# A change to a kernel

A Trainium2 kernel in Tile for eight cores. Each change is traced through the code before it is run; then its result is given, and at the end why.

## The inputs

From the reference program:

~~~python
D_MODEL = 1024
BATCH = 1
SEQ = 1024
DEPTH = 1
SSD_EXPAND = 2
SSD_D_INNER = SSD_EXPAND * D_MODEL
SSD_HEAD_DIM = 64
SSD_N_HEADS = SSD_D_INNER // SSD_HEAD_DIM
SSD_N_GROUPS = 4
SSD_HEADS_PER_GROUP = SSD_N_HEADS // SSD_N_GROUPS
SSD_D_STATE = 128
SSD_CONV_WIDTH = 4
SSD_CHUNK = 128
SSD_CONV_DIM = SSD_D_INNER + 2 * SSD_N_GROUPS * SSD_D_STATE
DT_MIN = 1e-3
DT_MAX = 1e-1
SC_WIDTH = D_MODEL
SC_CONV_WIDTH = 3
N_BRANCHES = 2
D_FF = 2816
FFN_CONV_WIDTH = 3
EPS = 1e-6
IN_SPLIT_SIZES = (SSD_D_INNER, SSD_CONV_DIM, SSD_N_HEADS,
                  SC_WIDTH, SC_WIDTH, SC_WIDTH, N_BRANCHES * D_MODEL)
D_IN_PROJ = sum(IN_SPLIT_SIZES)
kernel_name = "hybrid_ssd_shortconv_adaln_block"
~~~

The reference program's inputs, by name, type and shape, before any split over the cores:

~~~text
x: bfloat16 [1, 1024, 1024]
c: bfloat16 [1, 1024]
ada_w: bfloat16 [1, 1024, 6144]
ada_b: bfloat16 [1, 6144]
mix_pre_g: bfloat16 [1, 1024]
mix_post_g: bfloat16 [1, 1024]
w_in: bfloat16 [1, 1024, 10272]
ssd_conv_w: bfloat16 [1, 4, 3072]
ssd_conv_b: bfloat16 [1, 3072]
ssd_dt_bias: bfloat16 [1, 32]
ssd_a_log: bfloat16 [1, 32]
ssd_d: bfloat16 [1, 32]
ssd_norm_g: bfloat16 [1, 2048]
w_ssd_out: bfloat16 [1, 2048, 1024]
sc_conv_w: bfloat16 [1, 3, 1024]
w_sc_out: bfloat16 [1, 1024, 1024]
w_o: bfloat16 [1, 1024, 1024]
ffn_pre_g: bfloat16 [1, 1024]
ffn_post_g: bfloat16 [1, 1024]
w_up: bfloat16 [1, 1024, 5632]
ffn_conv_w: bfloat16 [1, 3, 5632]
ffn_conv_b: bfloat16 [1, 5632]
w_down: bfloat16 [1, 2816, 1024]
~~~

## The kernel

This version passes the check below. Lines that stand in the diff are not repeated here, as marked.

~~~python
import concourse.bass as bass
import concourse.tile as tile
from concourse import mybir
from contextlib import ExitStack
G = [list(range(8))]
BF = mybir.dt.bfloat16
F32 = mybir.dt.float32
AL = mybir.AluOpType
AF = mybir.ActivationFunctionType
MESH = ("core_a", "core_b", "hbm")
EPS = 1e-6
SYNC = mybir.DependencyInfo(mybir.DependencyClass.Sync, mybir.DependencyReason.DATA)
def input_shard_spec():
    return {"ada_w": (None, MESH, None), "c": (None, MESH)}
def kernel(tc, ins, outs):
    with ExitStack() as st:
        _body(tc, ins, outs, st)
def _body(tc, ins, outs, st):
    nc = tc.nc
# ... lines 20 to 25 stand in the diff
            inc = cc.remote_dma_broadcast_einops(dst, src, remote_sem=cc.sems[0], **{kind: pat})
            cc.wait_inc(cc.sems[0], inc, acquire=[dst])
    x_in, w_in = ins["x"][0], ins["w_in"][0]
    loads = []
    def load(out, in_, depth=4):
        d = nc.sync.dma_start(out=out, in_=in_)
        if len(loads) >= depth:
            tc.add_manual_dep(d.ins, loads[-depth].ins.name, SYNC, reason="bounded load queue")
        loads.append(d)
# ... lines 35 to 41 stand in the diff
    def mm():
        return psm.tile([128, 512], F32, name="mm")
    OB, OC, OX, OZ, OSB, OSC, OSH, OG, OD = 0, 128, 256, 512, 768, 896, 1024, 1152, 1408
# ... lines 45 to 53 stand in the diff
    load(adaw[:, 0:1024], ins["ada_w"][0, :, 0:1024])
    load(adaw[:, 1024:2048], ins["ada_w"][0, :, 1024:2048])
    rows = ea.tile([96, 128], BF, name="rows")
    rowS = ea.tile([5, 512], BF, name="rowS")
    rowC = ea.tile([3, 128], BF, name="rowC")
    rowF = ea.tile([4, 704], BF, name="rowF")
    r8 = lambda ap: ap.rearrange("(a p) -> a p", p=128)
    nc.scalar.dma_start(out=rows[0:48, :], in_=r8(ins["ada_b"][0]))
    nc.scalar.dma_start(out=rows[48:56, :], in_=r8(ins["mix_pre_g"][0]))
    ident = pers.tile([128, 128], BF, name="ident")
    ones = pers.tile([128, 128], BF, name="ones")
    tri = pers.tile([128, 128], BF, name="tri")
    slow = pers.tile([128, 128], BF, name="slow")
    pair = pers.tile([128, 128], F32, name="pair")
    mh = pers.tile([128, 4], F32, name="mh")
    nc.vector.memset(ones[:], 1.0)
    nc.vector.memset(mh[:], -0.5)
    nc.gpsimd.affine_select(out=ident[:], in_=ones[:], compare_op=AL.is_equal, fill=0.0, base=0,
                            pattern=[[-1, 128]], channel_multiplier=1)
    xts = []
    for t in range(8):
        xt = ea.tile([128, 1024], BF, name="xt%d" % t)
        load(xt[:], x_in[t * 128:(t + 1) * 128, :])
        xts.append(xt)
    wso = pers.tile([128, 16, 1024], BF, name="wso")
    wup = pers.tile([128, 8, 704], BF, name="wup")
    prmG = pers.tile([128, 96], F32, name="prmG")
    prmS = pers.tile([128, 4, 5], F32, name="prmS")
    prmC = pers.tile([128, 3], F32, name="prmC")
    prmF = pers.tile([128, 6, 4], F32, name="prmF")
    mod = pers.tile([128, 48], F32, name="mod")
    a1 = pers.tile([128, 8], F32, name="a1")
    a2 = pers.tile([128, 8], F32, name="a2")
    xres = pers.tile([128, 2, 512], BF, name="xres")
    gb1 = pers.tile([128, 512], BF, name="gb1")
    gb2 = pers.tile([128, 512], BF, name="gb2")
    grecv = pers.tile([128, 8, 2, 256], BF, name="grecv")
    screcv = [pers.tile([128, 8, 64], BF, name="screcv%d" % h) for h in range(2)]
    yrecv = [pers.tile([128, 8, 2, 64], BF, name="yrecv%d" % h) for h in range(2)]
    x1 = [pers.tile([128, 512], F32, name="x1_%d" % h) for h in range(2)]
    win = s1.tile([128, 8, 1412], BF, name="win")
    hT = s1.tile([128, 8, 1024], BF, name="hT")
    dtb = s1.tile([128, 4], BF, name="dtb")
    alog = s1.tile([128, 4], BF, name="alog")
    dcol0 = s1.tile([128, 2], BF, name="dcol0")
# ... lines 99 to 141 stand in the diff
    nc.vector.tensor_scalar(cf[:], cf[:], 0.5, 0.5, op0=AL.mult, op1=AL.add)
    nc.vector.tensor_tensor(cs[:], cf[:], cc_[:], op=AL.mult)
    def modpart(lo, hi):
        n = hi - lo
        mp = psf.tile([128, 32], F32, name="psc")
        for j in range(n):
            nc.tensor.matmul(mp[:, j:j + 1], adaw[:, (lo + j) * 128:(lo + j + 1) * 128], cs[:], start=True, stop=True)
        src = ea.tile([128, n], F32, name="msrc%d" % lo)
        dst = ea.tile([128, 8, n], F32, name="mdst%d" % lo)
        nc.vector.tensor_copy(src[:], mp[:, 0:n])
        exchange(dst[:], src[:], "repeat", "R p f -> S p R f")
        return dst
    def modsum(dst, lo, hi):
        nc.vector.tensor_reduce(mod[:, lo:hi], dst[:].rearrange("p r n -> p n r"), axis=mybir.AxisListType.X, op=AL.add)
        nc.vector.tensor_tensor(mod[:, lo:hi], mod[:, lo:hi], prmG[:, lo:hi], op=AL.add)
    m0 = modpart(0, 16)
    prt = psf.tile([128, 96], BF, name="tr")
# ... lines 159 to 207 stand in the diff
    state = s1.tile([128, 256], F32, name="state")
    cols = (OX, OX + 128, OB, OC)
    yT = [s1.tile([128, 2, 512], BF, name="yT%d" % h) for h in range(2)]
    scs = [s1.tile([128, 512], BF, name="scs%d" % h) for h in range(2)]
    chp = s1.tile([128, 2 + 1024], BF, name="chp")
    nc.gpsimd.memset(chp[:, 0:2], 0.0)
    def proj(col, n):
        p = mm()
        for k in range(8):
            nc.tensor.matmul(p[:], win[:, k, col:col + 128], hT[:, k, n * 512:(n + 1) * 512], start=(k == 0), stop=(k == 7))
        return p
    def xbc_part(i, n):
        p = proj(cols[i], n)
        o = 4 + n * 512
        nc.scalar.copy(upre[:, i, o:o + 512], p[:])
        acc = tmp.tile([128, 512], BF, name="cacc")
        nc.scalar.activation(acc[:], p[:], AF.Identity, scale=prmS[:, i, 3:4], bias=prmS[:, i, 4:5])
        for k in range(3):
            t2 = tmp.tile([128, 512], BF, name="ct")
            s = 3 - k
            nc.vector.tensor_scalar(t2[:], upre[:, i, o - s:o - s + 512], prmS[:, i, k:k + 1], None, op0=AL.mult)
            nc.vector.tensor_tensor(acc[:], acc[:], t2[:], op=AL.add)
        th = tmp.tile([128, 512], BF, name="th")
        nc.scalar.activation(th[:], acc[:], AF.Tanh)
        nc.vector.scalar_tensor_tensor(xbc[:, i, n * 512:(n + 1) * 512], th[:], 1.0, acc[:], op0=AL.add, op1=AL.mult)
    zs = {}
    def z_part(j, n):
        p = proj(OZ + j * 128, n)
        th = tmp.tile([128, 512], BF, name="th")
        nc.scalar.activation(th[:], p[:], AF.Tanh, scale=0.5)
        if j == 0:
            zs[n] = s1.tile([128, 2, 512], BF, name="zs")
        nc.vector.scalar_tensor_tensor(zs[n][:, j], th[:], 1.0, p[:], op0=AL.add, op1=AL.mult)
    def sc_part(n):
# ... lines 242 to 247 stand in the diff
        acc = tmp.tile([128, 512], BF, name="cacc")
        nc.vector.tensor_scalar(acc[:], chp[:, o:o + 512], prmC[:, 2:3], None, op0=AL.mult)
        for k in range(2):
            t2 = tmp.tile([128, 512], BF, name="ct")
# ... lines 252 to 257 stand in the diff
    gts = ea.tile([64, 2, 8, 256], BF, name="gts")
    dtx = s1.tile([128, 8, 4], F32, name="dtx")
    def gates(c):
        pg = mm()
        for k in range(8):
            nc.tensor.matmul(pg[:, 0:260], hT[:, k, c * 128:(c + 1) * 128], win[:, k, OG:OG + 260], start=(k == 0), stop=(k == 7))
        for b in range(2):
# ... lines 265 to 271 stand in the diff
        dtxf = dtx[:].rearrange("p c h -> p (c h)")
        nc.vector.tensor_scalar(ab[:], dtxf, -1.0, None, op0=AL.mult)
        nc.vector.tensor_tensor(ab[:], ab[:], dtxf, op=AL.max)
        nc.scalar.activation(e1[:], ab[:], AF.Exp, scale=-1.0)
# ... lines 276 to 282 stand in the diff
                                aex[:].unsqueeze(1).to_broadcast([128, 8, 4]), op=AL.mult)
        adtb = s1.tile([128, 32], BF, name="adtb")
        nc.vector.tensor_copy(adtb[:], adt[:])
        pd = psf.tile([128, 64], F32, name="psc")
        nc.tensor.matmul(pd[:, 0:32], slow[:], adtb[:], start=True, stop=True)
        nc.tensor.matmul(pd[:, 32:64], ones[:], adtb[:], start=True, stop=True)
# ... lines 289 to 340 stand in the diff
                for h in range(4):
                    hs = slice(h * 64, (h + 1) * 64)
                    nc.vector.scalar_tensor_tensor(state[:, hs], state[:, hs], dec[:, 32 + c * 4 + h:33 + c * 4 + h],
                                                   pst[:, hs], op0=AL.mult, op1=AL.add)
            stbs[c + 1] = tmp.tile([128, 256], BF, name="stb")
            nc.gpsimd.tensor_copy(stbs[c + 1][:], state[:])
        yd = tmp.tile([128, 2, 128], BF, name="yd")
        for j in range(2):
            nc.vector.scalar_tensor_tensor(yd[:, j], xbc[:, j, cs_], dcol[:, j:j + 1], py[:, j], op0=AL.mult, op1=AL.add)
        nc.vector.tensor_tensor(yT[n][:, :, ls], yd[:], zs[n][:, :, ls], op=AL.mult)
        if i4 == 3:
            exchange(yrecv[n][:], yT[n][:].rearrange("p c (s t) -> p c s t", s=8), "rearrange", "R p c S t -> S p R c t")
    def pairsum(s, name):
        p = psf.tile([128, 1], F32, name="psc")
        nc.tensor.matmul(p[:], pair[:], s[:], start=True, stop=True)
        r = L.tile([128, 1], F32, name=name)
        nc.vector.tensor_scalar(r[:], p[:], EPS, None, op0=AL.add)
        nc.gpsimd.tensor_tensor(r[:], r[:], mh[:, 0:1], op=AL.pow)
        return r
    r4 = lambda ap: ap.rearrange("p (r f) -> p r f", f=128)
    def s4_sc(th):
        p = mm()
        for r in range(8):
            for d in range(2):
                nc.tensor.matmul(p[d * 64:(d + 1) * 64, :], screcv[th][:, r], wsc[:, r, d * 512:(d + 1) * 512], start=(r == 0), stop=(r == 7))
        ysc = L.tile([128, 512], BF, name="ysc")
        nc.vector.scalar_tensor_tensor(r4(ysc[:]), grecv[:, 0:4, th, 128:256], 1.0, r4(p[:]), op0=AL.add, op1=AL.mult)
        return ysc
    def s4(th, ysc):
        yf = yrecv[th][:].rearrange("p r c t -> p (r c) t")
        sq = L.tile([128, 16, 64], BF, name="sq4")
        yg = L.tile([128, 16, 64], BF, name="yg")
        nc.scalar.activation(sq[:, 0:8], yf[:, 0:8], AF.Square)
        nc.vector.tensor_tensor(sq[:, 8:16], yf[:, 8:16], yf[:, 8:16], op=AL.mult)
# ... lines 375 to 380 stand in the diff
                for d in range(2):
                    nc.tensor.matmul(pq[d * 64:(d + 1) * 64, g:g + 1], sq[:, g * 4 + k], ones[:, 0:1], start=(k == 0), stop=(k == 3))
        rg = L.tile([128, 4], F32, name="rg")
        nc.vector.tensor_scalar(rg[:], pq[:], 1.0 / 512, EPS, op0=AL.mult, op1=AL.add)
# ... lines 385 to 390 stand in the diff
                    nc.tensor.matmul(p[d * 64:(d + 1) * 64, :], yg[:, g * 4 + k], wso[:, g * 4 + k, d * 512:(d + 1) * 512],
                                     start=(k == 0), stop=(k == 3))
            if g == 0:
                nc.scalar.activation(acc[:], p[:], AF.Copy, scale=rg[:, 0:1])
            else:
                nc.vector.scalar_tensor_tensor(acc[:], p[:], rg[:, g:g + 1], acc[:], op0=AL.mult, op1=AL.add)
# ... lines 397 to 407 stand in the diff
                nc.tensor.matmul(pm[d * 64:(d + 1) * 64, :], mixT[:, k % 4, (k // 4) * 64:(k // 4) * 64 + 64],
                                 wo[:, k, d * 512:(d + 1) * 512], start=(k == 0), stop=(k == 7))
# ... lines 410 to 424 stand in the diff
        h2s = L.tile([128, 8, 64], BF, name="h2s")
        for j in range(4):
            for d in range(2):
                kk = d * 4 + j
                o, i_ = h2s[:, kk], pt[:, j, d * 64:(d + 1) * 64]
                if d == 0:
                    nc.scalar.activation(o, i_, AF.Identity, scale=a2[:, kk:kk + 1], bias=mod[:, 24 + kk:25 + kk])
# ... lines 432 to 462 stand in the diff
    for i, (o, n) in enumerate(((0, 128), (128, 128), (256, 96), (352, 128), (480, 128), (608, 96))):
        small_params(prmF[0:n, i, :], rowF, o, n, 4)
    es.close()
    L = open_(sb("mid", reuse_waits="tile"))
    wsc = L.tile([128, 8, 1024], BF, name="wsc")
    wo = L.tile([128, 8, 1024], BF, name="wo")
# ... lines 469 to 494 stand in the diff
    wd = ff.tile([128, 2, 8, 1024], BF, name="wd")
    ups = [[ff.tile([128, 2 + 1024], BF, name="up%d%d" % (v, j)) for j in range(3)] for v in range(2)]
    h2[1] = ff.tile([128, 8, 8, 64], BF, name="h2_1")
    for v in range(2):
        for j in range(3):
            nc.gpsimd.memset(ups[v][j][:, 0:2], 0.0)
    JN = ((0, 128), (1, 128), (2, 96))
# ... lines 502 to 516 stand in the diff
            ac = ft.tile([128, 512], BF, name="ac%d" % v)
            p = mm()
            for k in range(8):
                nc.tensor.matmul(p[0:n, :], wup[:, k, col:col + n], h2[th][:, k].rearrange("p r t -> p (r t)"),
                                 start=(k == 0), stop=(k == 7))
            nc.scalar.copy(up[0:n, 2 + o:2 + o + 512], p[0:n, :])
            nc.scalar.activation(ac[0:n, :], p[0:n, :], AF.Identity, scale=prmF[0:n, pi, 2:3], bias=prmF[0:n, pi, 3:4])
            for k in range(2):
                t2 = ft.tile([128, 512], BF, name="ft2")
                nc.vector.tensor_scalar(t2[0:n, :], up[0:n, o + k:o + k + 512], prmF[0:n, pi, k:k + 1], None, op0=AL.mult)
                nc.vector.tensor_tensor(ac[0:n, :], ac[0:n, :], t2[0:n, :], op=AL.add)
            if v == 0:
                sg = ft.tile([128, 512], BF, name="sg")
                nc.scalar.activation(sg[0:n, :], ac[0:n, :], AF.Silu)
        dst = fA[:, j] if j < 2 else fB[0:n, :]
        nc.vector.tensor_tensor(dst, sg[0:n, :], ac[0:n, :], op=AL.mult)
        if j == 1:
# ... lines 534 to 565 stand in the diff
~~~

## The check

Each version is built for the chip and then run in the instruction-level simulator with its race detector on. The run must end, and the outputs must be finite and agree with the reference within bounds. A version can fail by a data race, a semaphore race, a deadlock, NaN or inf, wrong values, a read of memory that it has not written, or a refusal by the build. The simulator fills memory that was never written with NaN and refuses most reads of bytes that still belong to an earlier tile. Tile gives a tile its slot at its first write; tiles of one tag take their slots in the order in which the code first writes them, while other ready work may be reordered; a deadlock over slots is found when the kernel is built.

## Change 1, to the kernel above

~~~diff
--- before.py
+++ after.py
@@ -20,6 +20,8 @@
     pid = nc.partition_id()
     ds = bass.ds
     nstream = [0]
+    open_ = st.enter_context
+    open_(tc.manual_schedule(engines={mybir.EngineType.PE}))
     def exchange(dst, src, kind, pat):
         nstream[0] += 1
         with tc.collective(replica_groups=G, shared_outs=[dst], sems=1, stream="x%d" % nstream[0]) as cc:
@@ -35,7 +37,6 @@
         return d
     kp = lambda ap: ap.rearrange("(k p) n -> p k n", p=128)
     sb = lambda name, bufs=1, side=None, **kw: tc.sbuf_pool(name=name, bufs=bufs, side=side, **kw)
-    open_ = st.enter_context
     pers = open_(sb("pers"))
     psm = open_(tc.psum_pool(name="psm", bufs=3))
     psf = open_(tc.psum_pool(name="psf", bufs=1))
@@ -45,9 +46,9 @@
     s1s = ExitStack()
     s1 = s1s.enter_context(sb("s1", side="right"))
     tmp = s1s.enter_context(sb("tmp", bufs=2, side="right"))
+    mvp = s1s.enter_context(sb("mvp", bufs=5, side="right"))
     es = ExitStack()
     ea = es.enter_context(sb("early"))
-    xp = es.enter_context(sb("xt", bufs=3))
     cc_ = ea.tile([128, 1], BF, name="cc_")
     nc.scalar.dma_start(out=cc_[:], in_=ins["c"].rearrange("o p -> p o"))
     adaw = ea.tile([128, 6144], BF, name="adaw")
@@ -99,43 +100,46 @@
     grp = (pid // 2) * 128
     g0 = 8224
     sd = lambda out, in_: nc.sync.dma_start(out=out, in_=in_)
+    keep = tc.keep_in_program_order
+    pd_ = lambda out, in_: keep(nc.gpsimd.dma_start(out=out, in_=in_))
     def wload(dst, off, n):
         for hk in range(2):
             load(win[:, hk * 4:hk * 4 + 4, dst:dst + n], kp(w_in[hk * 512:hk * 512 + 512, ds(off, n)]))
     scw, scb = ins["ssd_conv_w"][0], ins["ssd_conv_b"]
-    wload(OB, grp + 4096, 128)
+    load(win[:, :, OD:OD + 4], kp(w_in[:, ds(pid * 4 + 5120, 4)]))
+    sd(dtb[:], ins["ssd_dt_bias"][:, ds(pid * 4, 4)].to_broadcast([128, 4]))
+    wload(OG, pid * 128 + g0, 128)
+    wload(OG + 128, pid * 128 + g0 + 1024, 128)
+    sd(alog[:], ins["ssd_a_log"][:, ds(pid * 4, 4)].to_broadcast([128, 4]))
+    wload(OC, grp + 4608, 128)
     for dst, off, n in ((256, grp + 2048, 128), (384, grp + 2560, 128), (0, pid * 256, 256)):
         sd(rowS[0:4, dst:dst + n], scw[:, ds(off, n)])
         sd(rowS[4:5, dst:dst + n], scb[:, ds(off, n)])
-    wload(OC, grp + 4608, 128)
+    wload(OB, grp + 4096, 128)
     wload(OX, pid * 256 + 2048, 256)
-    load(win[:, :, OD:OD + 4], kp(w_in[:, ds(pid * 4 + 5120, 4)]))
-    sd(dtb[:], ins["ssd_dt_bias"][:, ds(pid * 4, 4)].to_broadcast([128, 4]))
-    sd(alog[:], ins["ssd_a_log"][:, ds(pid * 4, 4)].to_broadcast([128, 4]))
-    wload(OG, pid * 128 + g0, 128)
-    wload(OG + 128, pid * 128 + g0 + 1024, 128)
     wload(OZ, pid * 256, 256)
-    for i in range(2):
-        for j in range(2):
-            sd(dcol0[i * 64:(i + 1) * 64, j:j + 1], ins["ssd_d"][:, ds(pid * 4 + 2 * j + i, 1)].to_broadcast([64, 1]))
     wload(OSC, pid * 128 + 6176, 128)
     wload(OSH, pid * 128 + 7200, 128)
     wload(OSB, pid * 128 + 5152, 128)
-    sd(rowC[:], ins["sc_conv_w"][0][:, ds(pid * 128, 128)])
     for i in range(4):
         load(adaw[:, 2048 + i * 1024:3072 + i * 1024], ins["ada_w"][0, :, 2048 + i * 1024:3072 + i * 1024])
-    sd(rows[56:64, :], r8(ins["ffn_pre_g"][0]))
-    sd(rows[64:72, :], r8(ins["mix_post_g"][0]))
-    sd(rows[72:80, :], r8(ins["ffn_post_g"][0]))
-    sd(rows[80:96, :], r8(ins["ssd_norm_g"][0]))
-    for dst, off in ((0, pid * 352), (352, pid * 352 + 2816)):
-        sd(rowF[0:3, dst:dst + 352], ins["ffn_conv_w"][0][:, ds(off, 352)])
-        sd(rowF[3:4, dst:dst + 352], ins["ffn_conv_b"][:, ds(off, 352)])
     for k in range(16):
         load(wso[:, k], ins["w_ssd_out"][0][k * 128:(k + 1) * 128, :])
-    for h in range(2):
-        for d in range(2):
-            sd(xres[d * 64:(d + 1) * 64, h, :], x_in[ds(pid * 64 + h * 512, 64), d * 512:(d + 1) * 512])
+    def pool_loads():
+        for i in range(2):
+            for j in range(2):
+                pd_(dcol0[i * 64:(i + 1) * 64, j:j + 1], ins["ssd_d"][:, ds(pid * 4 + 2 * j + i, 1)].to_broadcast([64, 1]))
+        pd_(rows[56:64, :], r8(ins["ffn_pre_g"][0]))
+        pd_(rows[64:72, :], r8(ins["mix_post_g"][0]))
+        pd_(rows[72:80, :], r8(ins["ffn_post_g"][0]))
+        pd_(rows[80:96, :], r8(ins["ssd_norm_g"][0]))
+        pd_(rowC[:], ins["sc_conv_w"][0][:, ds(pid * 128, 128)])
+        for dst, off in ((0, pid * 352), (352, pid * 352 + 2816)):
+            pd_(rowF[0:3, dst:dst + 352], ins["ffn_conv_w"][0][:, ds(off, 352)])
+            pd_(rowF[3:4, dst:dst + 352], ins["ffn_conv_b"][:, ds(off, 352)])
+        for h in range(2):
+            for d in range(2):
+                pd_(xres[d * 64:(d + 1) * 64, h, :], x_in[ds(pid * 64 + h * 512, 64), d * 512:(d + 1) * 512])
     cf = ea.tile([128, 1], F32, name="cf")
     cs = ea.tile([128, 1], BF, name="cs")
     nc.scalar.activation(cf[:], cc_[:], AF.Tanh, scale=0.5)
@@ -159,49 +163,46 @@
     nc.tensor.transpose(prt[:, 0:56], rows[0:56, :], ident[0:56, 0:56])
     nc.vector.tensor_copy(prmG[:, 0:56], prt[:, 0:56])
     dgs = []
+    sqs = {e: ea.tile([128, 1024], BF, name="sq" + e) for e in "ad"}
     for t in range(8):
         xt = xts[t]
-        sq = xp.tile([128, 1024], BF, name="sq")
-        ss = xp.tile([128, 1], F32, name="ss")
+        ss = ea.tile([128, 1], F32, name="ss%d" % t)
         if t not in (1, 4, 6):
-            nc.scalar.activation(sq[:], xt[:], AF.Square, scale=1.0 / 32, accum_out=ss[:])
+            nc.scalar.activation(sqs["a"][:], xt[:], AF.Square, scale=1.0 / 32, accum_out=ss[:])
         else:
-            nc.vector.scalar_tensor_tensor(sq[:], xt[:], 1.0 / 1024, xt[:], op0=AL.mult, op1=AL.mult, accum_out=ss[:])
+            nc.vector.scalar_tensor_tensor(sqs["d"][:], xt[:], 1.0 / 1024, xt[:], op0=AL.mult, op1=AL.mult, accum_out=ss[:])
         nc.vector.tensor_scalar(ss[:], ss[:], EPS, None, op0=AL.add)
         nc.gpsimd.tensor_tensor(ss[:], ss[:], mh[:, 0:1], op=AL.pow)
         dgt = ea.tile([128, 128], BF, name="dgt%d" % t)
         nc.vector.tensor_scalar(dgt[:], ident[:], ss[:], None, op0=AL.mult)
         dgs.append(dgt)
-    modsum(m0, 0, 16)
-    nc.vector.scalar_tensor_tensor(a1[:], mod[:, 8:16], 1.0, prmG[:, 48:56], op0=AL.add, op1=AL.mult)
-    for hf in range(2):
-        for kk in range(8):
-            pt = mm()
-            for t in range(4):
-                nc.tensor.matmul(pt[:, t * 128:(t + 1) * 128], xts[hf * 4 + t][:, kk * 128:(kk + 1) * 128], dgs[hf * 4 + t][:],
-                                 start=True, stop=True)
-            dsth = hT[:, kk, hf * 512:(hf + 1) * 512]
-            if kk % 2 == 0:
-                nc.scalar.activation(dsth, pt[:], AF.Identity, scale=a1[:, kk:kk + 1], bias=mod[:, kk:kk + 1])
-            else:
-                nc.vector.tensor_scalar(dsth, pt[:], a1[:, kk:kk + 1], mod[:, kk:kk + 1], op0=AL.mult, op1=AL.add)
-    nc.gpsimd.affine_select(out=tri[:], in_=ones[:], compare_op=AL.is_ge, fill=0.0, base=0,
-                            pattern=[[1, 128]], channel_multiplier=-1)
+        if t == 3:
+            modsum(m0, 0, 16)
+            nc.vector.scalar_tensor_tensor(a1[:], mod[:, 8:16], 1.0, prmG[:, 48:56], op0=AL.add, op1=AL.mult)
+    def hpart(hf, kk):
+        i = (hf * 8 + kk) % 6
+        pt = mm() if i % 2 == 0 else psf.tile([128, 512], F32, name=("pdf", "pea", "pyst")[i // 2])
+        for t in range(4):
+            nc.tensor.matmul(pt[:, t * 128:(t + 1) * 128], xts[hf * 4 + t][:, kk * 128:(kk + 1) * 128], dgs[hf * 4 + t][:],
+                             start=True, stop=True)
+        dsth = hT[:, kk, hf * 512:(hf + 1) * 512]
+        if kk % 2 == 0:
+            nc.scalar.activation(dsth, pt[:], AF.Identity, scale=a1[:, kk:kk + 1], bias=mod[:, kk:kk + 1])
+        else:
+            nc.vector.tensor_scalar(dsth, pt[:], a1[:, kk:kk + 1], mod[:, kk:kk + 1], op0=AL.mult, op1=AL.add)
+    keep(nc.gpsimd.affine_select(out=tri[:], in_=ones[:], compare_op=AL.is_ge, fill=0.0, base=0,
+                                 pattern=[[1, 128]], channel_multiplier=-1))
     nc.gpsimd.affine_select(out=slow[:], in_=ones[:], compare_op=AL.is_ge, fill=0.0, base=-1,
                             pattern=[[-1, 128]], channel_multiplier=1)
-    nc.gpsimd.memset(pair[:], 0.0)
+    keep(nc.gpsimd.memset(pair[:], 0.0))
     for b in (0, 64, -64):
         nc.gpsimd.affine_select(out=pair[:], in_=pair[:], compare_op=AL.not_equal, fill=1.0, base=b,
                                 pattern=[[-1, 128]], channel_multiplier=1)
+    pool_loads()
     def small_params(dst, src, o, n, r, scale=None):
         p = psf.tile([128, 8], BF, name="tr")
         nc.tensor.transpose(p[0:n, 0:r], src[:, o:o + n], ident[0:r, 0:r])
-        if scale is None:
-            nc.vector.tensor_copy(dst, p[0:n, 0:r])
-        else:
-            nc.vector.tensor_scalar(dst, p[0:n, 0:r], scale, None, op0=AL.mult)
-    for i in (2, 3, 0, 1):
-        small_params(prmS[:, i, :], rowS, i * 128, 128, 5, 0.5)
+        keep(nc.vector.tensor_scalar(dst, p[0:n, 0:r], scale or 1.0, None, op0=AL.mult))
     upre = s1.tile([128, 4, 4 + 1024], BF, name="upre")
     xbc = s1.tile([128, 4, 1024], BF, name="xbc")
     nc.gpsimd.memset(upre[:, :, 0:4], 0.0)
@@ -242,6 +243,7 @@
         p = proj(OSC, n)
         cb = tmp.tile([128, 512], BF, name="th")
         nc.scalar.copy(cb[:], p[:])
+        yield
         p = proj(OSH, n)
         o = 2 + n * 512
         nc.vector.tensor_tensor(chp[:, o:o + 512], cb[:], p[:], op=AL.mult)
@@ -252,6 +254,7 @@
             s = 2 - k
             nc.vector.tensor_scalar(t2[:], chp[:, o - s:o - s + 512], prmC[:, k:k + 1], None, op0=AL.mult)
             nc.vector.tensor_tensor(acc[:], acc[:], t2[:], op=AL.add)
+        yield
         p = proj(OSB, n)
         nc.vector.tensor_tensor(scs[n][:], acc[:], p[:], op=AL.mult)
         exchange(screcv[n][:], scs[n][:].rearrange("p (s t) -> p s t", s=8), "rearrange", "R p S t -> S p R t")
@@ -265,7 +268,7 @@
             nc.scalar.activation(gts[:, c // 4, 2 * (c % 4) + b], pg[b * 64:(b + 1) * 64, 0:256], AF.Tanh, scale=0.5)
         nc.vector.tensor_tensor(dtx[:, c], pg[:, 256:260], dtb[:], op=AL.add)
     w32 = lambda n: s1.tile([128, 32], F32, name=n)
-    dx, ab, e1, dt, adt, hdt, hdw = (w32(n) for n in ("dx", "ab", "e1", "dt", "adt", "hdt", "hdw"))
+    ab, e1, dt, adt, hdt, hdw = (w32(n) for n in ("ab", "e1", "dt", "adt", "hdt", "hdw"))
     dec = s1.tile([128, 64], F32, name="dec")
     dcol = s1.tile([128, 2], F32, name="dcol")
     def dt_chain():
@@ -276,7 +279,7 @@
         nc.scalar.activation(e1[:], e1[:], AF.Ln, bias=1.0)
         nc.vector.scalar_tensor_tensor(dt[:], dtxf, 0.0, e1[:], op0=AL.max, op1=AL.add)
         aex = s1.tile([128, 4], F32, name="aex")
-        nc.scalar.activation(aex[:], alog[:], AF.Exp)
+        keep(nc.scalar.activation(aex[:], alog[:], AF.Exp))
         nc.vector.tensor_scalar(aex[:], aex[:], -1.0, None, op0=AL.mult)
         dt3 = dt[:].rearrange("p (c h) -> p c h", h=4)
         nc.vector.tensor_tensor(adt[:].rearrange("p (c h) -> p c h", h=4), dt3,
@@ -289,52 +292,63 @@
         nc.scalar.activation(dec[:], pd[:], AF.Exp)
         nc.vector.tensor_scalar(hdt[:], dt[:], 0.5, None, op0=AL.mult)
         nc.vector.tensor_tensor(hdw[:], hdt[:], dec[:, 0:32], op=AL.mult)
-        nc.vector.tensor_scalar(dcol[:], dcol0[:], 0.5, None, op0=AL.mult)
-    stbs = {}
-    def chunk(c):
-        n, i4 = c // 4, c % 4
+        keep(nc.vector.tensor_scalar(dcol[:], dcol0[:], 0.5, None, op0=AL.mult))
+    stbs, pre = {}, {}
+    mvt = {}
+    def mvs():
+        for c in range(8):
+            mvt[c] = mvp.tile([128, 4, 128], BF, name="mv")
+            for h in range(4):
+                nc.gpsimd.tensor_scalar(mvt[c][:, h], tri[:], adt[:, c * 4 + h:c * 4 + h + 1], 1.0, op0=AL.mult, op1=AL.mult)
+    def cpre(c):
         cs_ = slice(c * 128, (c + 1) * 128)
-        ls = slice(i4 * 128, (i4 + 1) * 128)
         h4 = slice(c * 4, c * 4 + 4)
-        mv = tmp.tile([128, 4, 128], BF, name="mv")
-        for h in range(4):
-            nc.gpsimd.tensor_scalar(mv[:, h], tri[:], adt[:, c * 4 + h:c * 4 + h + 1], 1.0, op0=AL.mult, op1=AL.mult)
+        mv = mvt[c][:].rearrange("p h l -> p (h l)")
+        mT = tmp.tile([128, 4, 128], BF, name="mT")
         pdf = psf.tile([128, 512], F32, name="pdf")
-        pea = psf.tile([128, 512], F32, name="pea")
-        nc.tensor.matmul(pdf[:], slow[:], mv[:].rearrange("p h l -> p (h l)"), start=True, stop=True)
-        nc.tensor.matmul(pea[:], ones[:], mv[:].rearrange("p h l -> p (h l)"), start=True, stop=True)
-        mT = tmp.tile([128, 4, 128], BF, name="mT")
-        cea = tmp.tile([128, 4, 128], BF, name="cea")
+        nc.tensor.matmul(pdf[:], slow[:], mv, start=True, stop=True)
         nc.scalar.activation(mT[:].rearrange("p h l -> p (h l)"), pdf[:], AF.Exp)
-        if c > 0:
-            nc.scalar.activation(cea[:].rearrange("p h l -> p (h l)"), pea[:], AF.Exp)
         psc = psf.tile([128, 128], F32, name="psc")
         nc.tensor.matmul(psc[:], xbc[:, 2, cs_], xbc[:, 3, cs_], start=True, stop=True)
+        cea = None
+        if c > 0:
+            cea = tmp.tile([128, 4, 128], BF, name="cea")
+            pea = psf.tile([128, 512], F32, name="pea")
+            nc.tensor.matmul(pea[:], ones[:], mv, start=True, stop=True)
+            nc.scalar.activation(cea[:].rearrange("p h l -> p (h l)"), pea[:], AF.Exp)
         sm = tmp.tile([128, 128], BF, name="sm")
         nc.vector.tensor_tensor(sm[:], psc[:], tri[:], op=AL.mult)
         nc.vector.tensor_tensor(mT[:], mT[:], sm[:].unsqueeze(1).to_broadcast([128, 4, 128]), op=AL.mult)
         pt = psf.tile([128, 3, 128], BF, name="tr")
-        for i in range(3):
+        for i in (2, 0, 1):
             nc.tensor.transpose(pt[:, i], xbc[:, i, cs_], ident[:])
         xb = tmp.tile([128, 3, 128], BF, name="xb")
         nc.scalar.copy(xb[:], pt[:])
         xdt = tmp.tile([128, 4, 64], BF, name="xdt")
         xdw = tmp.tile([128, 4, 64], BF, name="xdw")
         xh = xb[:, 0:2].rearrange("p a (b c) -> p (a b) c", c=64)
+        if c < 7:
+            nc.gpsimd.tensor_tensor(xdw[:], xh, hdw[:, h4].unsqueeze(2).to_broadcast([128, 4, 64]), op=AL.mult)
         nc.gpsimd.tensor_tensor(xdt[:], xh, hdt[:, h4].unsqueeze(2).to_broadcast([128, 4, 64]), op=AL.mult)
-        nc.gpsimd.tensor_tensor(xdw[:], xh, hdw[:, h4].unsqueeze(2).to_broadcast([128, 4, 64]), op=AL.mult)
+        if c > 0:
+            nc.vector.tensor_tensor(cea[:], cea[:], xbc[:, 3, cs_].unsqueeze(1).to_broadcast([128, 4, 128]), op=AL.mult)
+        pre[c] = (mT, cea, xb, xdt, xdw)
+    def cpost(c):
+        n, i4 = c // 4, c % 4
+        cs_ = slice(c * 128, (c + 1) * 128)
+        ls = slice(i4 * 128, (i4 + 1) * 128)
+        mT, cea, xb, xdt, xdw = pre.pop(c)
         pyst = psf.tile([128, 512], F32, name="pyst")
         py = pyst[:, 0:256].rearrange("p (a b) -> p a b", a=2)
         pst = pyst[:, 256:512]
-        if c > 0:
-            nc.vector.tensor_tensor(cea[:], cea[:], xbc[:, 3, cs_].unsqueeze(1).to_broadcast([128, 4, 128]), op=AL.mult)
+        if c < 7:
+            nc.tensor.matmul(pst, xb[:, 2], xdw[:].rearrange("p h c -> p (h c)"), start=True, stop=True)
         for h in range(4):
             o = py[(h % 2) * 64:(h % 2) * 64 + 64, h // 2]
             nc.tensor.matmul(o, xdt[:, h], mT[:, h], start=True, stop=(c == 0))
             if c > 0:
                 nc.tensor.matmul(o, stbs[c][:, h * 64:(h + 1) * 64], cea[:, h], start=False, stop=True)
         if c < 7:
-            nc.tensor.matmul(pst, xb[:, 2], xdw[:].rearrange("p h c -> p (h c)"), start=True, stop=True)
             if c == 0:
                 nc.vector.tensor_copy(state[:], pst)
             else:
@@ -375,6 +389,7 @@
         for g in range(4):
             nc.vector.tensor_tensor(yg[:, g * 4:g * 4 + 4], yf[:, g * 4:g * 4 + 4],
                                     prmG[:, 80 + g * 4:84 + g * 4].unsqueeze(2).to_broadcast([128, 4, 64]), op=AL.mult)
+        yield
         pq = psf.tile([128, 4], F32, name="psc")
         for g in range(4):
             for k in range(4):
@@ -385,6 +400,7 @@
         nc.gpsimd.tensor_tensor(rg[:], rg[:], mh[:, 0:4], op=AL.pow)
         acc = L.tile([128, 512], F32, name="acc")
         for g in range(4):
+            yield
             p = mm()
             for k in range(4):
                 for d in range(2):
@@ -397,11 +413,13 @@
         mix = L.tile([128, 512], BF, name="mix")
         nc.vector.scalar_tensor_tensor(r4(mix[:]), grecv[:, 0:4, th, 0:128], 1.0, r4(acc[:]), op0=AL.add, op1=AL.mult)
         nc.vector.tensor_tensor(mix[:], mix[:], ysc[:], op=AL.add)
+        yield
         pt = psf.tile([128, 4, 128], BF, name="tr")
         for j in range(4):
             nc.tensor.transpose(pt[:, j], mix[:, j * 128:(j + 1) * 128], ident[:])
         mixT = L.tile([128, 4, 128], BF, name="mixT")
         nc.scalar.copy(mixT[:], pt[:])
+        yield
         pm = mm()
         for k in range(8):
             for d in range(2):
@@ -410,15 +428,18 @@
         s2 = L.tile([128, 1], F32, name="s2")
         junk = L.tile([128, 512], BF, name="junk")
         nc.scalar.activation(junk[:], pm[:], AF.Square, scale=0.5 / 32, accum_out=s2[:])
+        yield
         r2 = pairsum(s2, "r2")
         s3 = L.tile([128, 1], F32, name="s3")
         nc.vector.scalar_tensor_tensor(x1[th][:], pm[:], r2[:], gb1[:], op0=AL.mult, op1=AL.mult)
         nc.vector.tensor_tensor(x1[th][:], x1[th][:], xres[:, th], op=AL.add)
         junk = L.tile([128, 512], BF, name="junk")
         nc.scalar.activation(junk[:], x1[th][:], AF.Square, scale=1.0 / 32, accum_out=s3[:])
+        yield
         r3 = pairsum(s3, "r3")
         xn = L.tile([128, 512], BF, name="mix")
         nc.vector.tensor_scalar(xn[:], x1[th][:], r3[:], None, op0=AL.mult)
+        yield
         pt = psf.tile([128, 4, 128], BF, name="tr")
         for j in range(4):
             nc.tensor.transpose(pt[:, j], xn[:, j * 128:(j + 1) * 128], ident[:])
@@ -432,31 +453,51 @@
                 else:
                     nc.vector.tensor_scalar(o, i_, a2[:, kk:kk + 1], mod[:, 24 + kk:25 + kk], op0=AL.mult, op1=AL.add)
         exchange(h2[th][:], h2s[:], "repeat", "R p a b -> S p a R b")
-    for i in (2, 3, 0, 1):
+    for kk in range(8):
+        hpart(0, kk)
+    for c in range(4):
+        hpart(1, 2 * c)
+        hpart(1, 2 * c + 1)
+        gates(c)
+    for c in range(4, 8):
+        gates(c)
+    for i in (3, 2, 0, 1):
+        small_params(prmS[:, i, :], rowS, i * 128, 128, 5, 0.5)
+    exchange(grecv[0:64], gts[:], "rearrange", "R p h S f -> S p R h f")
+    xbc_part(3, 0)
+    dt_chain()
+    mvs()
+    for i in (2, 0, 1):
         xbc_part(i, 0)
-    for c in range(8):
-        gates(c)
-    exchange(grecv[0:64], gts[:], "rearrange", "R p h S f -> S p R h f")
-    dt_chain()
+    m1 = modpart(16, 48)
+    small_params(prmC[:], rowC, 0, 128, 3)
     z_part(0, 0)
     z_part(1, 0)
-    m1 = modpart(16, 48)
+    cpre(0)
+    sc = sc_part(0)
+    next(sc)
+    cpre(1)
+    cpost(0)
+    next(sc)
     prt = psf.tile([128, 96], BF, name="tr")
     nc.tensor.transpose(prt[:], rows[:], ident[0:96, 0:96])
-    nc.vector.tensor_copy(prmG[:, 56:96], prt[:, 56:96])
-    small_params(prmC[:], rowC, 0, 128, 3)
-    for c in range(2):
-        chunk(c)
+    keep(nc.vector.tensor_copy(prmG[:, 56:96], prt[:, 56:96]))
+    cpre(2)
+    cpost(1)
+    for _ in sc:
+        pass
     modsum(m1, 16, 48)
     nc.vector.scalar_tensor_tensor(a2[:], mod[:, 32:40], 1.0, prmG[:, 56:64], op0=AL.add, op1=AL.mult)
     gv = ea.tile([128, 16], F32, name="gv")
     nc.vector.scalar_tensor_tensor(gv[:, 0:8], mod[:, 16:24], 0.5, prmG[:, 64:72], op0=AL.mult, op1=AL.mult)
     nc.vector.tensor_tensor(gv[:, 8:16], mod[:, 40:48], prmG[:, 72:80], op=AL.mult)
+    cpre(3)
+    cpost(2)
     for i, gb in enumerate((gb1, gb2)):
         pb = mm()
         for kk in range(8):
             d, k = kk // 4, kk % 4
-            dg = ea.tile([128, 128], BF, name="dgb%d" % (kk % 4))
+            dg = ea.tile([128, 128], BF, name="dgb%d" % kk)
             nc.vector.tensor_scalar(dg[:], ident[:], gv[:, i * 8 + kk:i * 8 + kk + 1], None, op0=AL.mult)
             nc.tensor.matmul(pb[d * 64:(d + 1) * 64, k * 128:(k + 1) * 128], ones[:, 0:64], dg[:], start=True, stop=True)
         nc.scalar.copy(gb[:], pb[:])
@@ -469,26 +510,46 @@
     h2 = [L.tile([128, 8, 8, 64], BF, name="h2_0"), None]
     for k in range(8):
         load(wsc[:, k], ins["w_sc_out"][0][k * 128:(k + 1) * 128, :])
+    keep(sd(grecv[64:128, 0:4], grecv[0:64, 4:8]))
     for k in range(8):
         load(wo[:, k], ins["w_o"][0][k * 128:(k + 1) * 128, :])
-    sd(grecv[64:128, 0:4], grecv[0:64, 4:8])
     for dst, off in ((0, pid * 352), (352, pid * 352 + 2816)):
         for q in range(4):
             load(wup[:, 2 * q:2 * q + 2, dst:dst + 352], kp(ins["w_up"][0][q * 256:q * 256 + 256, ds(off, 352)]))
-    for c in range(2, 4):
-        chunk(c)
-    sc_part(0)
-    for i in (2, 3, 0, 1):
-        xbc_part(i, 1)
+    xbc_part(3, 1)
+    cpost(3)
+    xbc_part(2, 1)
+    xbc_part(0, 1)
+    xbc_part(1, 1)
     ysc0 = s4_sc(0)
-    s4(0, ysc0)
+    m = s4(0, ysc0)
+    next(m)
+    next(m)
+    cpre(4)
+    next(m)
+    next(m)
     z_part(0, 1)
+    cpre(5)
+    next(m)
+    next(m)
     z_part(1, 1)
-    for c in (4, 5):
-        chunk(c)
-    sc_part(1)
-    for c in (6, 7):
-        chunk(c)
+    cpost(4)
+    next(m)
+    sc = sc_part(1)
+    next(sc)
+    next(m)
+    cpre(6)
+    cpost(5)
+    next(sc)
+    next(m)
+    cpre(7)
+    cpost(6)
+    for _ in sc:
+        pass
+    next(m)
+    for _ in m:
+        pass
+    cpost(7)
     s1s.close()
     ff = open_(sb("ffn", side="right", reuse_waits="tile"))
     ft = open_(sb("ft", bufs=2, side="right", reuse_waits="tile"))
@@ -502,15 +563,15 @@
     for j in range(2):
         for r in range(8):
             load(wd[:, j, r], ins["w_down"][0][r * 352 + j * 128:r * 352 + j * 128 + 128, :], depth=2)
-    ysc1 = s4_sc(1)
-    s4(1, ysc1)
-    for r in range(8):
-        load(wso[0:96, r], ins["w_down"][0][r * 352 + 256:r * 352 + 352, :], depth=2)
     frA = [ff.tile([128, 8, 2, 64], BF, name="frA%d" % t) for t in range(2)]
     frB = [ff.tile([128, 8, 64], BF, name="frB%d" % t) for t in range(2)]
-    def ffn_up(th, fA, fB, j, n):
+    def ffn_up(th, j):
+        n = JN[j][1]
+        fA, fB = fAs[th], fBs[th]
         o = th * 512
         for v in range(2):
+            if v:
+                yield
             col = v * 352 + j * 128
             pi = v * 3 + j
             up = ups[v][j]
@@ -534,32 +595,69 @@
             exchange(frA[th][:], fA[:].rearrange("p c (s t) -> p c s t", s=8), "rearrange", "R p c S t -> S p R c t")
         if j == 2:
             exchange(frB[th][0:96], fB[0:96].rearrange("p (s t) -> p s t", s=8), "rearrange", "R p S t -> S p R t")
-    def down(th):
-        po = psf.tile([128, 512], F32, name=("pdf", "pea")[th])
-        for j, n in JN:
+    pos = {}
+    def down(th, js):
+        if 0 in js:
+            pos[th] = psf.tile([128, 512], F32, name=("pdf", "pea")[th])
+        po = pos[th]
+        for j in js:
             for r in range(8):
                 lh = frA[th][:, r, j] if j < 2 else frB[th][0:96, r]
                 for d in range(2):
                     rh = wd[:, j, r, d * 512:(d + 1) * 512] if j < 2 else wso[0:96, r, d * 512:(d + 1) * 512]
                     nc.tensor.matmul(po[d * 64:(d + 1) * 64, :], lh, rh, start=(j == 0 and r == 0), stop=(j == 2 and r == 7))
+    def final(th):
+        po = pos[th]
         s5 = L.tile([128, 1], F32, name="s2")
         junk = L.tile([128, 512], BF, name="junk")
         nc.scalar.activation(junk[:], po[:], AF.Square, scale=1.0 / 32, accum_out=s5[:])
+        yield
         r5 = pairsum(s5, "r2")
         t5 = L.tile([128, 512], F32, name="acc")
-        ob = L.tile([128, 512], BF, name="ob%d" % th)
+        ob = L.tile([128, 512], BF, name="mix")
         nc.vector.scalar_tensor_tensor(t5[:], po[:], r5[:], gb2[:], op0=AL.mult, op1=AL.mult)
         nc.vector.tensor_tensor(ob[:], t5[:], x1[th][:], op=AL.add)
         oall = wso[:, 8 + 4 * th:12 + 4 * th].rearrange("p a (b f) -> p (a b) f", f=512)
         exchange(oall, ob[:], "repeat", "R p f -> S p R f")
         for d in range(2):
-            (nc.sync, nc.scalar)[d].dma_start(
-                out=outs[0][0][th * 512:(th + 1) * 512, d * 512:(d + 1) * 512].rearrange("(r t) f -> t r f", t=64),
-                in_=oall[d * 64:(d + 1) * 64])
-    for th in range(2):
-        fA = ff.tile([128, 2, 512], BF, name="fA%d" % th)
-        fB = ff.tile([128, 512], BF, name="fB%d" % th)
-        for j, n in JN:
-            ffn_up(th, fA, fB, j, n)
-    down(0)
-    down(1)
+            sd(outs[0][0][th * 512:(th + 1) * 512, d * 512:(d + 1) * 512].rearrange("(r t) f -> t r f", t=64),
+               oall[d * 64:(d + 1) * 64])
+    def run(g):
+        for _ in g:
+            pass
+    fAs = [ff.tile([128, 2, 512], BF, name="fA%d" % t) for t in range(2)]
+    fBs = [ff.tile([128, 512], BF, name="fB%d" % t) for t in range(2)]
+    ysc1 = s4_sc(1)
+    m = s4(1, ysc1)
+    next(m)
+    run(ffn_up(0, 0))
+    for _ in range(5):
+        next(m)
+    u = ffn_up(0, 1)
+    next(u)
+    next(m)
+    run(u)
+    next(m)
+    for r in range(8):
+        load(wso[0:96, r], ins["w_down"][0][r * 352 + 256:r * 352 + 352, :], depth=2)
+    u = ffn_up(0, 2)
+    next(u)
+    next(m)
+    run(u)
+    next(m)
+    run(m)
+    down(0, (0, 1))
+    run(ffn_up(1, 0))
+    down(0, (2,))
+    f0 = final(0)
+    next(f0)
+    u = ffn_up(1, 1)
+    next(u)
+    run(f0)
+    run(u)
+    run(ffn_up(1, 2))
+    down(1, (0, 1))
+    down(1, (2,))
+    f1 = final(1)
+    next(f1)
+    run(f1)
~~~

### Trace

1. The diff in order.
- PE goes under `manual_schedule`; `open_` moves up.
- Pools: `mvp` (5 bufs, right) is new; `xt` goes.
- Loads: `win` parts are reordered; small loads move to the Pool queue in `pool_loads`, under `keep`.
- Norm: `sqs` has two fixed tiles, `ss0..7` live in `ea`, and `modsum(m0)` sits at t==3. `hpart` spreads over `mm`, `pdf`, `pea`, `pyst`.
- `small_params` always uses `tensor_scalar`.
- `sc_part`, `s4`, `ffn_up` and `final` become generators; `chunk` splits into `mvs`, `cpre`, `cpost`; `pst` comes first in `pyst`.
- The main order is rewritten; `dgb0..7`; the `grecv` copy moves up; `down` is split; `ob` takes tag `mix`; output DMAs all go on sync.

2. PSUM space. `psm` has 3 banks; `psf` tags `pdf`, `pea`, `pyst`, `psc`, `tr` make 5. That is 8 of 8, and `hpart` adds no tag. i = (hf*8+kk)%6: i=0 gives mm, 1 pdf, 3 pea, 5 pyst; each is [128,512] F32, one bank.

3. SBUF space, in bytes per partition, padded to 32.
- `pers`: 1024+512+32+32768+11264+384+96+32+96+192+64+2048+2048+8192+2048+4096+4096 = 68992.
- `s1`: 22592+16384+96+8224+8192+1024+4096+2048+2080+2048+128+768+256+32+32+64 = 68064.
- `tmp`: 8192 x 2 = 16384. `mvp`: 5120.
- Those come to 158560.
- `early`: 12320+2944+16384+64+576+1152+4096+256+2048+8192+64+2048 = 50144.
- `mid`: 40960 for `wsc`, `wo`, `h2_0`, plus 11424 = 52384.

The peak is 210944 against about 208 KiB, so about 1,900 spare. At that point the change costs +5120 -2048 (`mv`) -128 (`dx`) -2048 (`ob0`, `ob1`) = +896. After `s1s.close()`, `ffn` and `ft` need 73920 in 89568. It fits, though narrowly.

4. Do the `next` calls overrun? `s4` yields once before `pq`, four times in the g loop, then before the mix transposes, `pm`, `r2`, `r3` and the xn transposes: 10. For th=0: 2+2+2+1+1+1+1 = 10, then `for _ in m`. For th=1: 1+5+1+1+1+1 = 10, then `run(m)`. `sc_part` has two yields, and both uses do two `next` and drain. `ffn_up` and `final` have one each and are run out. No StopIteration, and no tail is lost.

5. `mv` slots. `mvs` writes 8 tiles into 5 slots before any `cpre`. Could mv[5] block Pool for ever? Its slot is that of mv[0], freed by the `pdf` matmul of `cpre(0)`, whose PE predecessors (projections, `modpart`, `small_params`, z) need nothing behind mv[5] on Pool. mv[6] needs `cpre(1)`'s two matmuls; the PE work before them needs `xbc` and `win` only. mv[7] needs `cpre(2)`, behind `cpost(0)` on PE, which needs `xdt`/`xdw` of chunk 0 from Pool. Those are of other tags, are ready, and may go ahead of mv[7], because only `mybir.EngineType.PE` is manual. No Pool instruction after `mvs` is under `keep`, so none pins that order.

6. `tmp` slots, two per tag. Order: pre0, pre1, post0, pre2, post1, pre3, post2, post3, pre4, pre5, post4, pre6, post5, pre7, post6, post7. At most two of `mT`, `xb`, `xdt` are live: at pre2 only chunk 1 is held, at pre6 only 5. The `th` tile `cb` lives across one yield, during which `cpre`/`cpost` take no `th`; `cacc` likewise. `zs` has one slot: zs[1] is first written in `z_part(0, 1)`, after `cpost(3)`, the last reader of zs[0]. `xdw` of chunk 7 is never written; its only reader stands under `if c < 7`.

7. PSUM tags in fixed PE order. `tr`, `psc` and `pdf` are each read out before the next user in program order: `pq` by `rg` in the same segment, `pt` of mix by `mixT` before its yield. `pm` is held over segments 8 to 9; meanwhile `next(sc)` takes one `mm`, leaving room. `pos[0]` holds `pdf` through `final(0)`, `pos[1]` takes `pea`, and later work uses `mm` and `psc`. PE order and slot order agree.

8. Written bits in `pyst`. The pst group (start and stop) finishes first on columns 256:512. The first `o` matmul with start=True clears the bank's bits in its quadrants, not the data, as the Trainium skill's PSUM page states; pst is complete and adds no more. For c>0, h=0 starts and immediately accumulates; h=2 later clears bits of the finished h=0. No open group is hit, and PE order is fixed. `down` interleaves `ffn_up(1, 0)` between its parts, but that writes `mm` banks, so `po`'s bits stay set.

9. Are the moved reads fed? `gates(0..3)` read hT halves written by `hpart(0, *)`; `gates(4..7)` come after `hpart(1, 0..7)`. `win` columns 1152:1412 come from two OG loads and OD. `prmS` is filled just before `xbc_part(3, 0)`; `prmC` before `sc_part(0)`; `tri` before `mvs`; `prmG[:, 56:96]` before `a2`, `gv` and `s4`. `rows[56:96]`, `rowC`, `rowF` and `xres` are written in `pool_loads` before every reader in program order.

10. Pool DMAs: the same transfers ran on a hardware queue, which cannot cast, so dtypes match; SWDGE takes plain copies. GpSimd gets no PSUM operand: `xh` is a view of SBUF `xb`. The exact reach of `keep_in_program_order` is not printed, but its uses follow the dependency order.

11. `wso[0:96, r]` is overwritten by loads after the eighth `next(m)`; the last g-loop read of `wso` is in the sixth. `oall` uses slices 8 to 15, and those writes follow the same reads. `ob` in tag `mix` follows the last `xn` reader, since `run(m)` precedes `final(0)`; for th=1 the slot is freed by the exchange and Tile orders it. `sqs` tiles are rewritten by a single engine each and never read.

12. Weighing. No certain fault appears. The riskiest new access is the write of mv[5..7] into recycled slots ahead of its readers; `engines={mybir.EngineType.PE}` closes it, since Pool may reorder. What remains is the margin of about 1,900 bytes and unseen behaviour of `keep` and manual scheduling. The forecast is that the version passes.

Verdict before the run: it passes the check (chance of passing: 77 in 100).

### Result

The version passed the check.

## Why change 1 passed

A near version read memory that it had not written, or went out of bounds:

~~~text
concourse.bass_interp.WorkerFailure: Worker process crashed during simulation: 1 (exit code 1), 2 (exit code 1), 3 (exit code 1), 5 (exit code 1), 6 (exit code 1), 7 (exit code 1), 8 (exit code 1)
Worker 1 raised RuntimeError: Attempt to read data for sbuf tensor prmC_164 (id: 30) accessed memory that's uninitialized
(The other workers' errors are in this exception's `raised`, and on stderr.)
~~~

From that version to this one:

~~~diff
--- before.py
+++ after.py
@@ -471,4 +471,5 @@
         xbc_part(i, 0)
     m1 = modpart(16, 48)
+    small_params(prmC[:], rowC, 0, 128, 3)
     z_part(0, 0)
     z_part(1, 0)
@@ -482,5 +483,4 @@
     nc.tensor.transpose(prt[:], rows[:], ident[0:96, 0:96])
     keep(nc.vector.tensor_copy(prmG[:, 56:96], prt[:, 56:96]))
-    small_params(prmC[:], rowC, 0, 128, 3)
     cpre(2)
     cpost(1)
@@ -531,8 +531,8 @@
     z_part(0, 1)
     cpre(5)
+    next(m)
+    next(m)
+    z_part(1, 1)
     cpost(4)
-    next(m)
-    next(m)
-    z_part(1, 1)
     next(m)
     sc = sc_part(1)
~~~

It could most easily break in the now split `sc_part(0)`. Its second segment, run by the second `next(sc)`, executes `nc.vector.tensor_scalar(acc[:], chp[:, o:o + 512], prmC[:, 2:3], None, op0=AL.mult)`. `prmC` has one writer, `small_params(prmC[:], rowC, 0, 128, 3)`. In the passing version that call stands before `z_part(0, 0)`, so the write precedes the read in program order and becomes a dependency.

In the near version the call stood after the second `next(sc)` and the `prmG` copy. The read then had no earlier writer, and the message names the tensor: "prmC_164 ... uninitialized". The rule fits the code and the message: in straight code like this, Tile by itself makes a read wait for no write of the same bytes that the code issues after it.

The third hunk shows the same kind of order. `cpost(4)` reads `zs[n][:, :, ls]` with n = 1, both j. `z_part(1, 1)` writes j = 1, so it must come first; the near version had `cpost(4)` before it. That would likely be a second refused read, of bytes that still belong to `zs[0]`, since `zs` has one slot; the run does not show it, since the `prmC` read stopped it.

On a chip. No chip run of this version is shown, and a pass in the simulator leaves that open.

The trace in hindsight. The forecast was right. Step 9 decided it with "`prmC` before `sc_part(0)`", the very order the near version broke.

Step 5 is false in "needs `xbc` and `win` only": the projections also read `hT`, the `modpart` matmuls `adaw` and `cs`, and `cpre` reads `slow`, `mv` and `ident`. None of these waits for mv[5], so its conclusion stands. The counts recompute: 210944 bytes with about 1,900 spare, and ten `next(m)` per `s4`.

A gap: step 6 checked the `zs` slot against `cpost(3)`, but no step checked that `z_part(1, 1)` precedes `cpost(4)`.

The pass settles the space margin and the feared `mv` deadlock for this build. Step 10 rested on the unprinted reach of `keep_in_program_order`.

To carry over. When a routine is split into generator segments interleaved by hand, check for each segment that every parameter or partial tile it reads is written earlier in the issued order, half by half where several calls fill one tile.
